# A change to a kernel

A Trainium2 kernel in raw Bass. Each change is traced through the code before it is run; then its result is given, and at the end why.

## The inputs

From the reference program:

~~~python
D_MODEL = 1024
BATCH = 1
SEQ = 256
DEPTH = 2
HEAD_DIM = 64
ROPE_THETA = 10000.0
RET_HEADS = 4
RET_DK = 64
RET_DV = 64
RET_CHUNK = 128
SWA_Q_HEADS = 6
SWA_KV_HEADS = 2
SWA_WINDOW = 128
SWA_BLOCK = 128
MLA_HEADS = 6
MLA_Q_RANK = 384
MLA_KV_RANK = 256
MLA_NOPE = 64
MLA_ROPE = 32
MLA_V = 64
MLA_BLOCK = 128
RET_W = RET_HEADS * RET_DV
SWA_W = SWA_Q_HEADS * HEAD_DIM
MLA_W = MLA_HEADS * MLA_V
D_MIX = RET_W + SWA_W + MLA_W
IN_SIZES = (
    RET_HEADS * RET_DK,
    RET_HEADS * RET_DK,
    RET_W,
    RET_W,
    SWA_Q_HEADS * HEAD_DIM,
    SWA_KV_HEADS * HEAD_DIM,
    SWA_KV_HEADS * HEAD_DIM,
    MLA_Q_RANK,
    MLA_KV_RANK,
    MLA_ROPE,
)
IN_COLS = sum(IN_SIZES)
N_EXPERTS = 16
N_GROUPS = 4
EXPERTS_PER_GROUP = N_EXPERTS // N_GROUPS
TOP_K = 2
D_EXPERT = 256
DEEPNORM_ALPHA = (2 * DEPTH) ** 0.25
DEEPNORM_BETA = (8 * DEPTH) ** -0.25
LN_EPS = 1e-5
RMS_EPS = 1e-6
NEG_INF = -1e30
DEPTH_2 = 1
N_ATTN_HEADS = 8
ATTN_WIDTH = N_ATTN_HEADS * HEAD_DIM
def setup_inputs(seed=0):
    out = dict(first_inputs(seed))
    for name, value in second_inputs(seed + 1).items():
        if name != "x":
            out[name + "_2"] = value
    return out
def setup_inputs(seed=0):
    import zlib
    import numpy as np
    out = dict(_drawn_inputs(seed))
    spreads = {}
    factors = {'ret_gn_w': 8.0,
     'swa_sinks': 8.0,
     'mla_q_norm_w': 5.343,
     'mla_kv_norm_w': 5.265,
     'norm1_g_2': 4.31,
     'conv_b_2': 6.33,
     'b_rg_2': 38.221,
     'b_ig_2': 32.626,
     'q_norm_g_2': 8.0,
     'k_norm_g_2': 8.0,
     'norm2_g_2': 9.439}
    for name, (base, spread) in spreads.items():
        noise = np.random.default_rng([zlib.crc32(name.encode()), seed]).standard_normal(out[name].shape)
        drawn = base * np.exp(spread * noise) if base else spread * noise
        out[name] = __import__('jax').numpy.asarray(drawn.astype(out[name].dtype))
    for name, factor in factors.items():
        out[name] = (out[name] * factor).astype(out[name].dtype)
    return out
~~~

## The kernel

This version passes the check below. Parts that the changes do not touch are left out, as marked.

~~~python
from contextlib import ExitStack
import numpy as np
import concourse.bass as bass
from concourse import mybir
P = 128
SEQ, D, NL = 256, 1024, 2
T = SEQ // P
KD = D // P
HD = 64
RET_H, SWA_H, SWA_KV, MLA_H = 4, 6, 2, 6
Q_RANK, KV_RANK, NOPE, ROPE_D, MLA_VD = 384, 256, 64, 32, 64
DQ = NOPE + ROPE_D
N_EXP, N_GRP, D_EXP = 16, 4, 256
PER_GRP = N_EXP // N_GRP
N_SLOT = N_GRP + 1
N_UNIT = N_SLOT * PER_GRP
# ... lines 17 to 33 left out
LAYER_JOBS = [
    ("xT0", 0), ("xT1", 1), ("xT2", 2), ("xT3", 3),
    ("lat0", 6), ("lat1", 7), ("lat2", 5),
    ("swa_v", 2), ("ret_q", 4), ("ret_k", 0), ("lat_ssq", 1),
    ("swa_q01", 3), ("swa_q2k", 2), ("ret_vg0", 4), ("ret_vg1", 0),
    ("ret_q_swap", 1), ("ret_k_swap", 3), ("mla_kr", 2),
    ("swa_s1_0", 6), ("swa_s1_1", 7), ("swa_s1_2", 5), ("swa_s0_0", 4), ("swa_s0_1", 0),
    ("mla_q0", 2), ("mla_q1", 1), ("mla_q2", 3),
    ("mla_k0", 6), ("mla_k1", 7), ("mla_k2", 5), ("mla_v0", 4), ("mla_v1", 0),
    ("mla_s1_0", 2), ("mla_s1_1", 1), ("mla_s1_2", 3), ("mla_s0_0", 6), ("mla_s0_1", 7),
    ("ret_s0", 5), ("ret_s1", 4), ("ret_s2", 0), ("ret_s3", 5),
    ("swa_pT0", 4), ("swa_pT1", 0), ("swa_pT2", 4), ("swa_pT3", 0), ("swa_pT4", 4), ("swa_pT5", 0),
    ("swa_o0", 6), ("swa_o1", 7), ("ret_o", 5), ("ret_oT", 4),
    ("mix0", 0), ("mix1", 1), ("mix2", 2), ("mix3", 3),
    ("mla_pT0", 6), ("mla_pT1", 4), ("mla_pT2", 6), ("mla_pT3", 4), ("mla_pT4", 6), ("mla_pT5", 4),
    ("mla_o0", 7), ("mla_o1", 5),
    ("x1T0", 6), ("x1T1", 7), ("x1T2", 5), ("x1T3", 4),
# ... lines 51 to 57 stand in the diff
FINAL_JOBS = [
    ("n1T0", 0), ("n1T1", 1), ("n1T2", 2), ("n1T3", 3),
    ("q0", 6), ("q1", 7), ("k0", 5), ("k1", 4),
    ("ssq0", 0), ("ssq1", 1), ("ssq2", 2), ("ssq3", 3),
    ("xl0", 0), ("z0", 6), ("z1", 7), ("z2", 5), ("z3", 4), ("xl1", 1), ("gl0", 2),
    ("sfx0", 3), ("sfx1", 0), ("sfx2", 1), ("sfx3", 2),
    ("z4", 6), ("z5", 7), ("z6", 5), ("z7", 4), ("gl1", 0),
    ("rg0", 1), ("rg1", 2), ("ig0", 3), ("ig1", 0), ("v0", 6),
    ("sfx4", 7), ("sfx5", 5), ("sfx6", 4), ("sfx7", 7), ("v1", 1),
    ("att0", 2), ("att1", 3),
    ("out0", 0), ("out1", 1), ("out2", 6), ("out3", 4),
    ("n2T0", 2), ("n2T1", 3), ("n2T2", 7), ("n2T3", 5),
    ("m0", 0), ("m1", 1), ("m2", 2), ("m3", 3),
    ("ff0", 6), ("ff1", 7),
]
UNIT_JOBS = ("lat0", "lat1", "lat2", "swa_v", "ret_q", "ret_k", "swa_q01", "swa_q2k")
UNIT_W = (256, 256, 192, 128, 256, 256, 256, 256, 256, 256)
UNITS_OF_SLOT = (4, 3, 3)
PROJ_PAIRS = (0, 512, 1536, 2048, 1024)
PROJ_JOBS = ("q0", "q1", "k0", "k1", "xl0", "xl1", "gl0", "gl1")
REPEATED = {"gu0": N_UNIT // 2, "gu1": N_UNIT // 2, "hT": N_UNIT, "sa0": 3, "sa1": 3,
# ... lines 79 to 101 stand in the diff
    front[N_UNIT - 1] = [("D", *STEPS[n][1:]) for n in (N_UNIT - 2, N_UNIT - 1)]
# ... lines 103 to 119 stand in the diff
BLOCK_KIND = {b: key for key, b in BLOCK_AT.items()}
BLOCKS = sorted(BLOCK_KIND)
def blocks_used():
    order = []
    for n in range(N_UNIT + 2):
        if n < N_UNIT and LAST_STEP[STEPS[n][1:]] == n:
            order.append(BLOCK_AT["A", *STEPS[n][1:]])
        if n >= 2 and LAST_STEP[STEPS[n - 2][1:]] == n - 2 and STEPS[n - 2][2] < PER_GRP - 1:
# ... lines 128 to 144 stand in the diff
    count, where = [0] * 8, {}
    for name, bank in jobs:
        where[name] = (bank, count[bank])
        count[bank] += REPEATED.get(name, 1)
    return where, count
def tables():
    pos = np.arange(SEQ, dtype=np.float32)
    row = np.arange(P)
    def rope_table(dim, first_row):
        half = dim // 2
        inv = (10000.0 ** (-np.arange(0, dim, 2, dtype=np.float32) / np.float32(dim))).astype(np.float32)
        ang = (pos[None, :] * inv[(row - first_row) % half][:, None]).astype(np.float32)
        sign = np.where((row - first_row) % dim < half, -1.0, 1.0)[:, None]
        return np.cos(ang.astype(np.float64)), np.sin(ang.astype(np.float64)) * sign
    def swap_table(dim):
        swap = np.zeros((P, P))
# ... lines 161 to 175 left out
    tie = np.zeros((PER_GRP, PER_GRP))
    for e in range(PER_GRP):
        tie[e, :e] = 1.0
    return {
# ... lines 180 to 190 left out
        "tie": np.broadcast_to(tie.reshape(1, -1), (P, PER_GRP * PER_GRP)),
        "ln_eps": np.full((P, 1), LN_EPS), "rms_eps": np.full((P, 1), RMS_EPS), "one": np.ones((P, 1)),
# ... lines 193 to 198 left out
    def __init__(self, eng, sem, start=0):
        self.eng, self.sem, self.start, self.n = eng, sem, start, 0
# ... lines 201 to 204 left out
def build(nc, a, out):
    ctx = ExitStack()
    with ctx:
        def sb(name, shape):
            return ctx.enter_context(nc.sbuf_tensor(name, shape, F32))
        def sem(name):
            return ctx.enter_context(nc.semaphore(name))
# ... lines 212 to 218 left out
        X = sb("X", [P, T, D])
        XT = region("XT", [P, KD, SEQ])
        LNB = sb("LNB", [P, 2, D])
        WA = region("WA", [P, 9472])
        WE = region("WE", [P, 12480])
        WB = region("WB", [P, KD * D])
        AC = region("AC", [P, 10240])
        small = sb("small", [P, 1440])
        UNIT = 2048
# ... lines 228 to 241 left out
        BH = [over(f"BH{p}", where, word, [P, UNIT]) for p, (where, word) in enumerate((
            ("AC", 0), ("AC", 2 * UNIT), ("WB", 0), ("WB", 2 * UNIT)))]
        BL = [over(f"BL{p}", where, word, [P, UNIT]) for p, (where, word) in enumerate((
            ("AC", UNIT), ("AC", 3 * UNIT), ("WB", UNIT), ("WB", 3 * UNIT)))]
        X1H, X1L = over("X1H", "AC", 0, [P, T, D]), over("X1L", "AC", UNIT, [P, T, D])
        SEL = over("SEL", "XT", 0, [P, T, N_SLOT * P])
        SELT = over("SELT", "WA", 4 * UNIT, [P, N_SLOT * SEQ])
        SMALL_W = P // 2
        XSA = over("XSA", "WA", 0, [P, 2, KD, 2 * P])
        XSB = over("XSB", "WA", 2 * UNIT, [P, 2, 2, KD, P])
        XSC = AC[:, 4 * UNIT:4 * UNIT + KD * SMALL_W].rearrange("p (k q) -> p k q", k=KD)
        Y = [over(f"Y{g}", "WA", g * UNIT, [P, 2, D]) for g in range(N_GRP)]
        YC = over("YC", "AC", 4 * UNIT, [P, 2, D // 2])
# ... lines 255 to 278 left out
        for s in range(2):
            ar = Arena(WE, s * E_SLOT)
            w_gu.append(ar.take(KD, 2 * D_EXP))
            w_dn.append(ar.take(D_EXP // P, D))
# ... lines 283 to 285 left out
        w_out = Arena(WB).take(KD, D)
# ... lines 287 to 313 left out
        conv_u, glT, rgT, igT, lruA = (ar.take(4, SEQ) for _ in range(5))
# ... lines 315 to 318 left out
        square_out = WB[:, 0:D], WA[:, 0:D]
        ln_square = WA[:, 0:D], AC[:, 0:D]
        centred = [WA[:, (1 + t) * D:(2 + t) * D] for t in range(T)], [XT[:, 4 * t:4 * t + 4, :].rearrange("p k n -> p (k n)") for t in range(T)]
# ... lines 322 to 338 left out
        gov, sg = ar.take(T, PER_GRP), ar.take(N_SLOT, PER_GRP)
# ... lines 340 to 350 left out
        tie = tb("tie").rearrange("p (a b) -> p a b", b=PER_GRP)
# ... lines 352 to 359 left out
        in_final, _ = place_jobs(FINAL_JOBS)
# ... lines 361 to 369 left out
        def read(name, l, m=0):
            bank, n = count_of(name, l)
            return psum_read[bank], n + m + 2
        def bank(name):
            return psum[(in_layer if name in in_layer else in_final)[name][0]]
# ... lines 375 to 386 left out
        blk_in = [sem(f"blk_in{s}") for s in range(N_RAW)]
        blk_high, blk_low = ([sem(f"blk_{n}{p}") for p in range(N_PAIR)] for n in ("high", "low"))
        blk_used = sem("blk_used")
        raw_free = sem("raw_free")
        x_ready = sem("x_ready")
        lat_squared, kr_turned = sem("lat_squared"), sem("kr_turned")
        rows_turned = sem("rows_turned")
        rstd_ready = sem("rstd_ready")
        ret_cos, ret_roped = sem("ret_cos"), sem("ret_roped")
        ret_gate_w, uq_turned = sem("ret_gate_w"), sem("uq_turned")
        maxed = {n: sem(f"{n}_maxed") for n in ("swa", "mla")}
        expd = {n: sem(f"{n}_expd") for n in ("swa", "mla")}
        normed = {n: sem(f"{n}_normed") for n in ("swa", "mla")}
        gn_squared, gn_var, gn_logged, gn_rooted, ret_out = (sem(n) for n in (
            "gn_squared", "gn_var", "gn_logged", "gn_rooted", "ret_out"))
        ln_mean, ln_squared, ln_centred, ln_logged, ln_rooted, x1_ready = (sem(n) for n in (
# ... lines 403 to 409 stand in the diff
        xt_high = sem("xt_high")
        hid_ready = sem("hid_ready")
        dve_moe, dve_fin, act_fin = sem("dve_moe"), sem("dve_fin"), sem("act_fin")
        proj_in = [sem(f"proj_in{s}") for s in range(2)]
        proj_high, proj_low = ([sem(f"proj_{n}{s}") for s in range(3)] for n in ("high", "low"))
        rms_rooted, rms_rows = sem("rms_rooted"), sem("rms_rows")
        qk_squared, qk_rstd_ok = sem("qk_squared"), sem("qk_rstd_ok")
        bd_zero, pad_zero, conv_done = sem("bd_zero"), sem("pad_zero"), sem("conv_done")
        consts2 = sem("consts2")
        log1pd, soft, masked_sp = sem("log1pd"), sem("soft"), sem("masked_sp")
        wexp, w_masked = sem("wexp"), sem("w_masked")
        lru_la, lru_at, lru_m2, lru_sq, gel_in, gel_t, lru_mix, sp_lam = (
            sem(n) for n in ("lru_la", "lru_at", "lru_m2", "lru_sq", "gel_in", "gel_t", "lru_mix", "sp_lam"))
        up_in, down_in = [sem(f"up_in{s}") for s in range(2)], [sem(f"down_in{s}") for s in range(2)]
        ff_used, relu_done, stored = sem("ff_used"), sem("relu_done"), sem("stored")
        def token(t):
# ... lines 426 to 433 left out
        def rounded(b, l):
            return blk_high[pair_of(b)], l * split_turns(b) + split_turn_of(b)
        def rested(b, l):
            return blk_low[pair_of(b)], l * split_turns(b) + split_turn_of(b)
        def done_with(b, l):
            kind, rank, j = BLOCK_KIND[b]
            n = LAST_STEP[rank, j]
            if kind == "B":
                return full(f"gu{n % 2}", l, n // 2)
            if b not in USED:
                jobs, m = SLOT_JOBS[STEPS[n][0]]
                return full(jobs[-1], l, m)
            return blk_used, l * len(USED) + USED.index(b) + 1
# ... lines 447 to 458 left out
        def _(sp):
            for t in range(T):
                sp.dma_start(X[:, t, :], a["x"][0, t * P:(t + 1) * P, :]).then_inc(x_in[t], 16)
            for l in range(NL):
# ... lines 463 to 492 left out
                def load_block(b):
                    kind, rank, j = BLOCK_KIND[b]
                    if b - N_RAW in BLOCKS:
                        sp.wait_ge(*(done_with if BLOCK_KIND[b - N_RAW][1] == SMALL_RANK else rested)(b - N_RAW, l))
                    e = bass.ds(group_of[rank] * PER_GRP + j, 1)
                    if kind == "D":
                        src = a["exp_w_down"][bass.ds(l, 1), e].rearrange("o e (c p) n -> p (o e c) n", p=P)
                        dst = raw[b % N_RAW].rearrange("p (c n) -> p c n", c=2)
                    else:
                        rows = slice(0, KD // 2) if kind == "A" else slice(KD // 2, KD)
# ... lines 503 to 510 left out
                for b in BLOCKS:
                    rank = BLOCK_KIND[b][1]
                    if rank not in group_of:
                        group_of[rank] = sp.value_load(ranked_group[0:1, rank:rank + 1], min_val=0, max_val=N_GRP - 1)
                    load_block(b)
            w2 = a["w_in_2"][0].rearrange("(p k) n -> p k n", k=KD)
            for p, col in enumerate(PROJ_PAIRS):
                if p < 2:
                    sp.wait_ge(*rested(BLOCK_AT["BD"[p], LAST_RANK, PER_GRP - 1], NL - 1))
# ... lines 520 to 560 left out
        def _(pool):
# ... lines 562 to 564 left out
            for l in range(NL):
# ... lines 566 to 587 left out
                for n, (src, name) in enumerate(((ret_qT, "ret_q"), (ret_kT, "ret_k"))):
# ... lines 589 to 597 left out
            with nc.allow_non_contiguous_dma(reason="small vectors"):
                for n, name in enumerate(("w_rg_2", "w_ig_2")):
# ... lines 600 to 634 left out
        def _(act):
# ... lines 636 to 646 left out
            def high_up(slot, raw):
                nc.scalar.copy(WH_up[slot], raw).then_inc(high_made[slot], 1)
            def high_down(slot, s, loaded, n):
                act.wait_ge(loaded[s], n * 16)
                nc.scalar.copy(WH_dn[slot], w_dn[s]).then_inc(high_made[slot], 1)
            act.wait_ge(raw0_in, 16)
            act.dma_start(tab[:, P:], a["tables"][:, P:]).then_inc(tab_in, 16)
            def high_proj(u):
# ... lines 655 to 657 left out
                if u < 2:
                    act.wait_ge(*(rested, done_with)[u](BLOCK_AT["D", LAST_RANK, PER_GRP - 3], NL - 1))
# ... lines 660 to 663 left out
                nc.scalar.copy(PH[u % 3][:, :, :], raw_proj(u)).then_inc(proj_high[u % 3], 1)
            def deviations(l, which):
                for t in range(T):
# ... lines 667 to 671 left out
                    nc.scalar.activation(lrs[:, t, :], lrs[:, t, :], ACT.Ln, bias=tb("ln_eps"), scale=1.0 / D).then_inc(ln_logged, 1)
                    act.wait_ge(ln_logged, n)
                    nc.scalar.activation(lrs[:, t, :], lrs[:, t, :], ACT.Exp, scale=-0.5).then_inc(ln_rooted, 1)
            def exp_and_ln():
                nc.scalar.preload_act_table_set("natural_log_exp_and_others")
            for l in range(NL):
                def high_unit(u):
                    if u == 0:
                        act.wait_ge(raw0_in, (l + 1) * 16)
                    elif u % 2 == 0 or u == 1:
                        s = u // 2 % 2
                        loads = ((1, 3, 4), (4, 11))[s][u // 4]
                        act.wait_ge(raw_in[s], l * (RAW_DMAS[s] * 16) + loads * 16)
                    if u >= 3:
                        act.wait_ge(*full(UNIT_JOBS[u - 3], l))
                    nc.scalar.copy(QH[u % 3][:, :, 0:UNIT_W[u]], raw_unit(u)).then_inc(unit_high[u % 3], 1)
# ... lines 688 to 695 stand in the diff
                    act.wait_ge(*full(f"xT{n}", l))
                    nc.scalar.copy(XTH[:, 2 * n:2 * n + 2, :], bank(f"xT{n}")[:, :]).then_inc(xt_high, 1)
                high_unit(1)
                high_unit(2)
                turn = slice(NOPE, P)
                for n, w in ((0, 512), (1, 512), (2, 256)):
                    act.wait_ge(*full(f"lat{n}", l))
                    nc.scalar.activation(lat_sq[:, 2 * n:2 * n + w // SEQ, :], bank(f"lat{n}")[:, 0:w],
                                         ACT.Square).then_inc(lat_squared, 1)
                    high_unit(3 + n)
                act.wait_ge(*full("swa_v", l))
                nc.scalar.copy(swa_v, bank("swa_v")[:, 0:T * P]).then_inc(*took("swa_v"))
                high_unit(6)
                act.wait_ge(*full("ret_q", l))
                nc.scalar.copy(ret_qT, bank("ret_q")[:, :]).then_inc(*took("ret_q"))
                high_unit(7)
                act.wait_ge(*full("ret_k", l))
                nc.scalar.copy(ret_kT, bank("ret_k")[:, :]).then_inc(*took("ret_k"))
# ... lines 714 to 716 left out
                if l == 0:
                    nc.scalar.copy(before_r[:, :], tb("before"))
                    nc.scalar.copy(ones_r[:, :], ones).then_inc(counts_in, 1)
# ... lines 720 to 730 left out
                nc.scalar.copy(swa_kT, bank("swa_q2k")[:, SEQ:2 * SEQ]).then_inc(*took("swa_q2k"))
                for t in range(T):
                    act.wait_ge(*full(f"ret_vg{t}", l))
                    nc.scalar.copy(ret_v[:, t, :], bank(f"ret_vg{t}")[:, 0:256])
                    nc.scalar.activation(ret_g[:, t, :], bank(f"ret_vg{t}")[:, 256:512], ACT.Silu).then_inc(*took(f"ret_vg{t}"))
                act.wait_ge(*full("mla_kr", l))
                nc.scalar.copy(mla_kT[turn, :, :], spread(bank("mla_kr")[turn, 0:SEQ], 1, [P - NOPE, MLA_H, SEQ])).then_inc(*took("mla_kr"))
                exp_and_ln()
                softmax_exp("swa", l, swa_p1, swa_p0, 1.0)
                for n in range(3):
                    act.wait_ge(*full(f"mla_k{n}", l))
                    nc.scalar.copy(mla_kT[0:NOPE, 2 * n:2 * n + 2, :], bank(f"mla_k{n}")[0:NOPE, :]).then_inc(*took(f"mla_k{n}"))
                for t in range(T):
                    act.wait_ge(*full(f"mla_v{t}", l))
                    nc.scalar.copy(mla_v[:, t, :], bank(f"mla_v{t}")[:, 0:MLA_H * MLA_VD]).then_inc(*took(f"mla_v{t}"))
                for h in range(0, 6, 2):
                    act.wait_ge(*full(f"swa_pT{h}", l))
                    nc.scalar.copy(swa_pT[:, h, :], bank(f"swa_pT{h}")[:, 0:3 * P]).then_inc(*took(f"swa_pT{h}"))
                act.wait_ge(*full("swa_o0", l))
                nc.scalar.copy(XT[:, 2:4, :], bank("swa_o0")[:, :]).then_inc(*took("swa_o0"))
                act.wait_ge(*full("swa_o1", l))
                nc.scalar.copy(XT[:, 4, :], bank("swa_o1")[:, 0:SEQ]).then_inc(*took("swa_o1"))
# ... lines 753 to 760 left out
                nc.scalar.copy(XT[:, 0:2, :], bank("ret_oT")[:, :]).then_inc(*took("ret_oT"))
                for h in range(0, 6, 2):
                    act.wait_ge(*full(f"mla_pT{h}", l))
                    nc.scalar.copy(mla_pT[:, h, :], bank(f"mla_pT{h}")[:, 0:3 * P]).then_inc(*took(f"mla_pT{h}"))
                act.wait_ge(*full("mla_o0", l))
                nc.scalar.copy(XT[:, 5:7, :], bank("mla_o0")[:, :]).then_inc(*took("mla_o0"))
                act.wait_ge(*full("mla_o1", l))
                nc.scalar.copy(XT[:, 7, :], bank("mla_o1")[:, 0:SEQ]).then_inc(*took("mla_o1"))
                deviations(l, 0)
                def high_rows(t):
                    act.wait_ge(x1_ready, l * T + t + 1)
                    nc.scalar.copy(X1H[:, t, :], X[:, t, :]).then_inc(rows_high, 1)
                def features_of(n):
                    act.wait_ge(*full(f"x1T{n}", l))
                    nc.scalar.copy(XT[:, 4 * (n % 2):4 * (n % 2) + 4, token(n // 2)], bank(f"x1T{n}")[:, :]).then_inc(*took(f"x1T{n}"))
                for n in range(2):
                    features_of(n)
                high_rows(0)
                features_of(2)
                high_rows(1)
                act.wait_ge(*full("router", l))
                nc.scalar.activation(sc, bank("router")[:, 0:2 * N_EXP], ACT.Exp, scale=-1.0).then_inc(*took("router"))
                def selection_T(n):
                    act.wait_ge(*full(f"selT{n}", l))
                    nc.scalar.copy(SELT[:, n * 512:(n + 1) * 512], bank(f"selT{n}")[:, :]).then_inc(*took(f"selT{n}"))
                for k in range(KD):
                    act.wait_ge(*full(f"ga{k}", l))
                    nc.scalar.copy(XSA[:, 0, k, :], bank(f"ga{k}")[:, 0:2 * P]).then_inc(gathered, 1)
# ... lines 789 to 797 stand in the diff
                def gate_of(n):
                    job, w = f"gu{n % 2}", P if STEPS[n][0] == SMALL else D_EXP
                    act.wait_ge(*full(job, l, n // 2))
                    nc.scalar.activation(hsig[n % 2][:, 0:w], bank(job)[:, 0:w], ACT.Silu).then_inc(silu_done, 1)
                def hidden_high(n):
                    act.wait_ge(*full("hT", l, n))
                    if STEPS[n][0] == SMALL:
                        nc.scalar.copy(small_hid[n % 2], bank("hT")[:, 0:P]).then_inc(*took("hT"))
                    else:
                        nc.scalar.copy(HTH[n % 2][:, :], bank("hT")[:, 0:2 * P]).then_inc(hid_high, 1)
                def slot_high(slot):
                    jobs, m = SLOT_JOBS[slot]
                    for half, job in enumerate(jobs):
                        act.wait_ge(*full(job, l, m))
                        dst = YC[:, 0, :] if slot == SMALL else Y[slot][:, 0, half * 512:(half + 1) * 512]
                        nc.scalar.copy(dst, bank(job)[:, :]).then_inc(y_high, 1)
                for n in range(N_UNIT):
                    for key in SPLIT_FRONT[n]:
                        high_block(*key)
                    gate_of(n)
                    for key in SPLIT_BEHIND[n]:
                        high_block(*key)
                    if n >= 1:
                        hidden_high(n - 1)
                    if n >= 2 and STEPS[n - 2][2] == PER_GRP - 1:
                        slot_high(STEPS[n - 2][0])
                hidden_high(N_UNIT - 1)
# ... lines 825 to 828 left out
                slot_high(STEPS[-1][0])
# ... lines 830 to 833 left out
            def rms_rows_of(n):
                for t in range(T):
                    r, half = rss[:, t:t + 1], rss_half[:, t:t + 1]
                    if n == 0:
                        act.wait_ge(x_ready, NL * T + t + 1)
                        link(nc.scalar.activation(square_out[n], X[:, t, :], ACT.Square, scale=D ** -0.5, accum_out=r))
                        link(nc.scalar.activation(r, r, ACT.Ln, bias=tb("rms_eps")))
                    else:
                        act.wait_ge(*read(f"out{2 * t}", NL))
                        link(nc.scalar.activation(square_out[n][:, 0:512], X[:, t, 0:512], ACT.Square, scale=D ** -0.5, accum_out=half))
                        link(nc.scalar.activation(half, half, ACT.Identity, bias=tb("rms_eps")))
                        act.wait_ge(*read(f"out{2 * t + 1}", NL))
                        link(nc.scalar.activation(square_out[n][:, 0:512], X[:, t, 512:D], ACT.Square, scale=D ** -0.5, accum_out=r))
# ... lines 847 to 860 left out
            for n, name in enumerate(("q0", "q1", "k0", "k1")):
# ... lines 862 to 873 left out
            def recurrent_input(n):
# ... lines 875 to 879 left out
                nc.scalar.copy(xl_pad[:, 2 * n:2 * n + 2, CONV - 1:], bank(job)[:, :].rearrange("p (a b) -> p a b", b=SEQ)
                               ).then_inc(*took(job))
            def gate_input(n):
                act.wait_ge(*full(f"gl{n}", NL))
                nc.scalar.copy(glT[:, 2 * n:2 * n + 2, :], bank(f"gl{n}")[:, :]).then_inc(*took(f"gl{n}"))
            def copy_values(t):
                act.wait_ge(*full(f"v{t}", NL))
                nc.scalar.copy(st_v[:, t, :], bank(f"v{t}")[:, :]).then_inc(*took(f"v{t}"))
            def softplus_rests(heads):
# ... lines 889 to 895 left out
                for h in heads:
                    nc.scalar.activation(stW[:, h, :], stW[:, h, :], ACT.Ln, bias=tb("one")).then_inc(log1pd, 1)
# ... lines 898 to 913 left out
            for n, (dst, b) in enumerate(((rgT, brg), (igT, big))):
# ... lines 915 to 933 left out
            for n in range(2):
                act.wait_ge(*full(f"att{n}", NL))
                nc.scalar.copy(XT[:, 2 * n:2 * n + 2, :], bank(f"att{n}")[:, :]).then_inc(*took(f"att{n}"))
# ... lines 937 to 966 left out
        def _(pe):
            def product(dst, pairs, first=True, last=True):
                for n, (lhsT, rhs) in enumerate(pairs):
                    ins = nc.tensor.matmul(dst, lhsT, rhs, start=first and n == 0, stop=last and n == len(pairs) - 1)
# ... lines 971 to 975 left out
            def split_features(slot, cols):
                parts = []
                for k in range(KD):
                    high, low = WH_up[slot][:, k, cols], WL_up[slot][:, k, cols]
                    parts += [(high, XTH[:, k, :]), (high, XTL[:, k, :]), (low, XTH[:, k, :])]
                return parts
            def split_product(dst, slot, cols, ready=None):
                parts = split_features(slot, cols)
# ... lines 984 to 988 left out
            def split_down(slot, n, s, names, l, first, last):
# ... lines 990 to 992 left out
                for c in range(2):
                    high, low = HIDH[s][:, c, token(n // 2)], HIDL[s][:, c, token(n // 2)]
                    parts += [(high, WH_dn[slot][:, c, cols]), (high, WL_dn[slot][:, c, cols]), (low, WH_dn[slot][:, c, cols])]
                ins = product(bank(names[n])[:, :], parts, first, last)
                if last:
                    ins.then_inc(*made(names[n]))
                return ins
            def keep_warm(job, l, n):
                pe.wait_ge(*free(job, l))
                for _ in range(n):
                    nc.tensor.matmul(bank(job)[:, 0:P], ident, ident, start=True, stop=True)
            def transpose_rows(prefix, src, l, ready, n_ready, spare, n_warm):
                for t in range(T):
                    keep_warm(spare, l, n_warm[t])
                    pe.wait_ge(ready, n_ready + (t + 1))
                    for n in range(4):
# ... lines 1009 to 1011 left out
                        for k in (2 * n, 2 * n + 1):
                            c = (k % 2) * SEQ + t * P
                            ins = nc.tensor.transpose(bank(name)[:, c:c + P], src[:, t, k:D:KD], ident)
# ... lines 1015 to 1031 left out
            def scores(name, kq, l):
# ... lines 1033 to 1042 left out
                for n, heads in enumerate((range(4), range(4, 6))):
# ... lines 1044 to 1053 left out
            for l in range(NL):
# ... lines 1055 to 1075 left out
                keep_warm("lat0", l, 6 if l else 20)
# ... lines 1077 to 1164 left out
                def mix_part(n, chunks, first, last):
                    cols = slice((n % 2) * 512, (n % 2 + 1) * 512)
                    return product(bank(f"mix{n}")[:, :], [(XT[:, k, token(n // 2)], w_out[:, k, cols]) for k in chunks], first, last)
# ... lines 1168 to 1192 left out
                def features_of(t):
                    pe.wait_ge(x1_ready, l * T + t + 1)
                    for n in (2 * t, 2 * t + 1):
                        job = f"x1T{n}"
                        pe.wait_ge(*free(job, l))
                        for k in range(4):
                            ins = nc.tensor.transpose(tile_of(job, k, P), X[:, t, 4 * (n % 2) + k:D:KD], ident)
                        ins.then_inc(*made(job))
                def router_part(t, half):
                    pe.wait_ge(*read(f"x1T{2 * t + half}", l))
                    return product(tile_of("router", t, N_EXP), [(XT[:, k, token(t)], router[:, k, :])
                                                                 for k in range(4 * half, 4 * half + 4)], half == 0, half == 1)
                features_of(0)
                keep_warm("router", l, 10)
                pe.wait_ge(router_in, 32)
                router_part(0, 0)
                features_of(1)
                router_part(0, 1)
# ... lines 1211 to 1217 stand in the diff
                ranks, first_tile, second_tile = bank("rank"), gsel_r[:, 0:N_GRP], gsel_r[:, N_GRP:2 * N_GRP]
                both = ranks[:, N_GRP:3 * N_GRP].rearrange("p (a b) -> p a b", a=2)
                nc.tensor.matmul(ranks[:, 0:N_GRP], before_r[:, :], first_tile, start=True, stop=True)
                nc.tensor.matmul(both, ones_r[:, :], spread(first_tile, 1, [P, 2, N_GRP]), start=True, stop=False)
                nc.tensor.matmul(ranks[:, N_GRP:2 * N_GRP], before_r[:, :], second_tile, start=False, stop=False)
                nc.tensor.matmul(ranks[:, 2 * N_GRP:3 * N_GRP], ones_r[:, :], second_tile, start=False, stop=True).then_inc(*made("rank"))
                keep_warm("ga0", l, 11)
                pe.wait_ge(rows_low, (l + 1) * T)
                pe.wait_ge(sel_made, (l + 1) * T)
                def gather(dst, k, cols):
                    return product(dst, [pair for t in range(T) for pair in (
                        (X1H[:, t, k * P:(k + 1) * P], SEL[:, t, cols]), (X1L[:, t, k * P:(k + 1) * P], SEL[:, t, cols]))])
                def selection_T(n, block, i):
                    return nc.tensor.transpose(tile_of(f"selT{n}", block, P), SEL[:, i % 2, (i // 2) * P:(i // 2 + 1) * P].bitcast(F32), ident)
                def slot_gates(g):
                    at = 2 * P + g * PER_GRP
                    return product(bank("selT2")[:, at:at + PER_GRP], [
# ... lines 1235 to 1237 left out
                for k in range(KD):
                    pe.wait_ge(*free(f"ga{k}", l))
                    gather(bank(f"ga{k}")[:, 0:2 * P], k, slice(0, 2 * P)).then_inc(*made(f"ga{k}"))
                for i in range(4):
                    ins = selection_T(0, i, i)
                ins.then_inc(*made("selT0"))
                for k in range(KD):
                    pe.wait_ge(*free(f"gb{k}", l))
                    gather(bank(f"gb{k}")[:, 0:2 * P + SMALL_W], k, slice(2 * P, 4 * P + SMALL_W)).then_inc(*made(f"gb{k}"))
                    if k < 4:
                        ins = selection_T(1, k, 4 + k)
                        if k == 3:
                            ins.then_inc(*made("selT1"))
                            pe.wait_ge(gates_ready, l + 1)
                    else:
                        ins = slot_gates(k - 4)
                for i in range(2):
                    selection_T(2, i, 8 + i)
                slot_gates(SMALL).then_inc(*made("selT2"))
                def unit_up(n):
# ... lines 1258 to 1266 stand in the diff
                            pe.wait_ge(*on_raw(b, l))
                            rows = raw[b % N_RAW].rearrange("p (k u c q) -> p k c u q", k=KD // 2, u=2, c=2)
                        else:
                            pe.wait_ge(*rested(b, l))
                            high, low = (w[pair_of(b)][:, :].rearrange("p (k n) -> p k n", k=KD // 2) for w in (BH, BL))
                        for k in range(KD // 2):
# ... lines 1273 to 1278 stand in the diff
                            else:
                                xh, xl = (XSA[:, x, kk, slot * P:(slot + 1) * P] if slot < 2 else XSB[:, slot - 2, x, kk, :]
                                          for x in range(2))
                                ins = product(bank(job)[:, :], [(xh, high[:, k, :]), (xh, low[:, k, :]), (xl, high[:, k, :])], first, end)
                        if part == 0 and last:
                            ins.then_inc(blk_used, 1)
                    ins.then_inc(*made(job))
                def hidden_T(n):
                    pe.wait_ge(*free("hT", l, n))
                    pe.wait_ge(*read(f"gu{n % 2}", l, n // 2))
                    for c in range(1 if STEPS[n][0] == SMALL else 2):
                        ins = nc.tensor.transpose(tile_of("hT", c, P), hsig[n % 2][:, c * P:(c + 1) * P], ident)
                    ins.then_inc(*made("hT"))
                def unit_down(n):
                    slot, rank, j = STEPS[n]
                    jobs, m = SLOT_JOBS[slot]
                    b, first, end = BLOCK_AT["D", rank, j], j == 0, j == PER_GRP - 1
                    pe.wait_ge(*(on_raw if slot == SMALL else rested)(b, l))
# ... lines 1297 to 1300 left out
                    if slot == SMALL:
# ... lines 1302 to 1308 left out
                    else:
                        high, low = (w[pair_of(b)][:, :].rearrange("p (c n) -> p c n", c=2) for w in (BH, BL))
                        for half, job in enumerate(jobs):
# ... lines 1312 to 1318 left out
                    if not end and LAST_STEP[rank, j] == n:
                        ins.then_inc(blk_used, 1)
                def scatter(n, slots, first=False, last=False):
                    t, half = n // 2, n % 2
                    pairs = []
                    for g in slots:
                        to = SELT[:, g * SEQ + t * P:g * SEQ + (t + 1) * P]
                        if g == SMALL:
# ... lines 1327 to 1330 left out
                    ins = product(bank(f"y{n}")[:, :], pairs, first, last)
                    if last:
                        ins.then_inc(*made(f"y{n}"))
                for n in range(N_UNIT):
# ... lines 1335 to 1341 left out
                early, late = (0, 1, SMALL, 2), (3,)
                for slot in early:
                    jobs, m = SLOT_JOBS[slot]
# ... lines 1345 to 1349 left out
                hidden_T(N_UNIT - 1)
                unit_down(N_UNIT - 2)
# ... lines 1352 to 1354 left out
                unit_down(N_UNIT - 1)
                for n in range(4):
                    if n < 2:
                        pe.wait_ge(*read(f"sa{n}", l, 2))
                    scatter(n, late, last=True)
            l = NL
            transpose_rows("n1T", xn, l, rms_rows, 0, "q0", (32, 2))
            keep_warm("q0", l, 4)
# ... lines 1363 to 1376 left out
            def gates():
                pe.wait_ge(bd_in, 64)
                pe.wait_ge(conv_done, 2)
                for n, pre in enumerate(("rg", "ig")):
# ... lines 1381 to 1392 left out
            def values(t):
                pe.wait_ge(*free(f"v{t}", l))
                for u in (8, 9):
                    unit_ready(u)
                    ins = product(tile_of(f"v{t}", u - 8), [pair for k in range(KD) for pair in (
                        (XTH[:, k, token(t)], PH[u % 3][:, k, :]), (XTH[:, k, token(t)], PL[u % 3][:, k, :]),
                        (XTL[:, k, token(t)], PH[u % 3][:, k, :]))])
                ins.then_inc(*made(f"v{t}"))
# ... lines 1401 to 1413 left out
            def out_part(n, chunks, first, last):
                ins = product(bank(f"out{n}")[:, :], [
                    ((XT if k < 4 else lruH)[:, k % 4, token(n // 2)], w_out[:, k, (n % 2) * 512:(n % 2 + 1) * 512])
                    for k in chunks], first, last)
                if last:
# ... lines 1419 to 1437 left out
            values(0)
            for h in range(ST_GROUP, ST_H):
                suffix_of(h)
            values(1)
# ... lines 1442 to 1463 left out
            keep_warm("ff0", l, 2)
# ... lines 1465 to 1470 left out
            def chunk_down(m, s, first=False, last=False):
                pe.wait_ge(low_made[2 + s], unit(m))
                pe.wait_ge(hid_ready, hidden(2 * m + s))
                for n in range(4):
                    ins = split_down(2 + s, n, s, ("m0", "m1", "m2", "m3"), l, first, last)
                if not last:
# ... lines 1477 to 1485 left out
            chunk_down(N_CHUNK // 2 - 1, 1, last=True)
        @block.vector
        def _(dve):
            v = nc.vector
            def layer_norm(l, link, which, jobs, loaded, done):
                base = l * 4 + (which - 1) * T
                def summed(t):
# ... lines 1493 to 1500 left out
                    v.tensor_scalar(minus_mean[:, t, :], row_sum[:, t, 0:1], row_sum[:, t, 1:2], -1.0 / D, ALU.add, ALU.mult
# ... lines 1502 to 1519 left out
            def softmax_scores(name, l, p1, p0, mask):
# ... lines 1521 to 1525 left out
                for n, (h0, k) in enumerate(((0, 4), (4, 2))):
# ... lines 1527 to 1559 left out
            def low_up(slot, raw, n):
                dve.wait_ge(high_made[slot], n)
                v.tensor_tensor(WL_up[slot], raw, WH_up[slot].bitcast(F32), ALU.subtract).then_inc(low_made[slot], 1)
            def low_down(slot, s, n):
                dve.wait_ge(high_made[slot], n)
                v.tensor_tensor(WL_dn[slot], w_dn[s], WH_dn[slot].bitcast(F32), ALU.subtract).then_inc(low_made[slot], 1)
# ... lines 1566 to 1576 left out
            for l in range(NL):
# ... lines 1578 to 1605 left out
                for n, (dst, job) in enumerate(((ret_qT, "ret_q_swap"), (ret_kT, "ret_k_swap"))):
# ... lines 1607 to 1641 left out
                def low_block(*key):
                    b = BLOCK_AT[key]
                    dve.wait_ge(*rounded(b, l))
                    v.tensor_tensor(BL[pair_of(b)][:, :], raw[b % N_RAW], BH[pair_of(b)][:, :].bitcast(F32), ALU.subtract
                                    ).then_inc(blk_low[pair_of(b)], 1)
# ... lines 1647 to 1650 left out
                for half in range(2):
                    at = N_GRP * P + half * SMALL_W
                    ins = v.tensor_scalar(column[:, at:at + SMALL_W], tb("place")[:, 0:SMALL_W], float(N_GRP * P), None, ALU.add)
# ... lines 1654 to 1670 left out
                def beaten_by(val, n, buf1, buf2, dst, limit=None, chosen=None):
# ... lines 1672 to 1677 left out
                    if limit is not None:
# ... lines 1679 to 1682 left out
                dve.wait_ge(*full("rank", l))
                ranks = bank("rank")[:, 0:2 * N_GRP].rearrange("p (t g) -> p t g", t=T)
                link(v.tensor_tensor(sizes, bank("rank")[:, 2 * N_GRP:3 * N_GRP], tb("lower_first"), ALU.add))
# ... lines 1686 to 1688 left out
                v.scalar_tensor_tensor(place_of, spread(first_at, 1, [P, T, N_GRP]), float(P), ranks, ALU.mult, ALU.add
                                       ).then_inc(*took("rank"))
                dve.wait_ge(*read("rank", l))
# ... lines 1692 to 1700 left out
                for k in range(KD):
                    dve.wait_ge(gathered, l * 2 * KD + k + 1)
                    v.tensor_tensor(XSA[:, 1, k, :], bank(f"ga{k}")[:, 0:2 * P], XSA[:, 0, k, :].bitcast(F32), ALU.subtract
                                    ).then_inc(*took(f"ga{k}"))
# ... lines 1705 to 1711 left out
                v.tensor_tensor(gov, gov, spread(gden, 2, [P, T, PER_GRP]), ALU.mult).then_inc(gates_ready, 1)
                for k in range(KD):
                    dve.wait_ge(gathered, l * 2 * KD + KD + k + 1)
                    v.tensor_tensor(XSB[:, :, 1, k, :], bank(f"gb{k}")[:, 0:2 * P].rearrange("p (g q) -> p g q", g=2),
                                    XSB[:, :, 0, k, :].bitcast(F32), ALU.subtract).then_inc(*took(f"gb{k}"))
                    if k == 5:
                        low_block("A", 0, 0)
                dve.wait_ge(*full("selT2", l))
                v.tensor_copy(SELT[:, SMALL * SEQ:N_SLOT * SEQ], bank("selT2")[:, 0:SEQ])
                v.tensor_copy(sg.rearrange("p g e -> p (g e)"), bank("selT2")[:, SEQ:SEQ + N_UNIT]).then_inc(*took("selT2"))
                low_block("B", 0, 0)
                def gated(n):
                    slot, _, j = STEPS[n]
                    job, w = f"gu{n % 2}", P if slot == SMALL else D_EXP
                    if n == 0:
                        dve.wait_ge(*read("selT2", l))
                    dve.wait_ge(silu_done, l * N_UNIT + n + 1)
                    h = hsig[n % 2][:, 0:w]
                    v.scalar_tensor_tensor(h, h, sg[:, slot, j:j + 1], bank(job)[:, w:2 * w], ALU.mult, ALU.mult).then_inc(*took(job))
                def hidden_low(n):
                    if STEPS[n][0] == SMALL:
                        return
                    dve.wait_ge(hid_high, l * wide_steps(N_UNIT) + wide_steps(n + 1))
                    v.tensor_tensor(HTL[n % 2][:, :], bank("hT")[:, 0:2 * P], HTH[n % 2][:, :].bitcast(F32), ALU.subtract
                                    ).then_inc(*took("hT"))
                def slot_low(slot):
                    jobs, _ = SLOT_JOBS[slot]
                    done = [s for s, _, j in STEPS if j == PER_GRP - 1]
                    n = sum(len(SLOT_JOBS[s][0]) for s in done[:done.index(slot)])
                    for half, job in enumerate(jobs):
                        dve.wait_ge(y_high, l * (2 * N_SLOT - 1) + n + half + 1)
                        y = YC[:, :, :] if slot == SMALL else Y[slot][:, :, half * 512:(half + 1) * 512]
                        v.tensor_tensor(y[:, 1, :], bank(job)[:, :], y[:, 0, :].bitcast(F32), ALU.subtract).then_inc(*took(job))
                for n in range(N_UNIT):
                    for key in SPLIT_FRONT[n]:
                        low_block(*key)
                    if n + 1 == N_UNIT:
                        dve.wait_ge(*rested(BLOCK_AT["D", LAST_RANK, PER_GRP - 1], l))
                        v.memset(marks[:, 10 + 2 * T + l:11 + 2 * T + l], 0.0).then_inc(raw_free, 1)
                    gated(n)
                    for key in SPLIT_BEHIND[n]:
                        low_block(*key)
                    if n >= 1:
                        hidden_low(n - 1)
                    if n >= 2 and STEPS[n - 2][2] == PER_GRP - 1:
                        slot_low(STEPS[n - 2][0])
                hidden_low(N_UNIT - 1)
                if l == NL - 1:
                    low_proj(0)
                    dve.wait_ge(*done_with(BLOCK_AT["B", LAST_RANK, PER_GRP - 1], l))
                    low_proj(1)
                slot_low(STEPS[-1][0])
# ... lines 1764 to 1802 left out
            for n, (dst, gain, job) in enumerate(((st_qT, qg2, "q0"), (st_qT, qg2, "q1"), (st_kT, kg2, "k0"), (st_kT, kg2, "k1"))):
# ... lines 1804 to 1896 left out
def kernel(**inputs):
# ... lines 1898 to 1901 left out
    arrays["in_tables"] = np.ascontiguousarray(np.concatenate(list(tables().values()), axis=1).astype(np.float32))
    aps = {n[3:]: nc.dram_tensor(n, v.shape, mybir.dt.from_np(v.dtype), kind="ExternalInput").ap() for n, v in arrays.items()}
    out = nc.dram_tensor("out", (1, SEQ, D), F32, kind="ExternalOutput").ap()
# ... lines 1905 to 1907 left out
~~~

## The check

Each version is built for the chip and then run in the instruction-level simulator with its race detector on. The run must end, and the outputs must be finite and agree with the reference within bounds. A version can fail by a data race, a semaphore race, a deadlock, NaN or inf, wrong values, a read of memory that it has not written, or a refusal by the build. The simulator fills memory that was never written with NaN and refuses most reads of bytes that still belong to an earlier tile. The race detector takes semaphore waits and drains, with what follows from them, as order. Queue order serves between TensorE's matmuls and transposes, except in the row-tile case below; on another engine it does not order a compute instruction's write after an earlier compute instruction's read, whatever the distance. It also counts as data races, when nothing orders them, two engines on one PSUM bank and 32-partition quadrant, reads included; two matmuls from different row tiles of one tiling mode into one bank and quadrant; and two Pool instructions in which different Q7 cores both read or both write the same 16 partitions, the cores being counted from each operand's start partition. A wait on an engine's compute instruction covers its earlier compute instructions. Most reads of SBUF or PSUM bytes last written under another tensor's name are refused, padding included.

## Change 1, to the kernel above

~~~diff
--- before.py
+++ after.py
@@ -51,7 +51,7 @@
     ("router", 0), ("rank", 1),
     ("ga0", 2), ("ga1", 3), ("ga2", 5), ("ga3", 6), ("ga4", 1), ("ga5", 2), ("ga6", 3), ("ga7", 5),
     ("gb0", 6), ("gb1", 1), ("gb2", 2), ("gb3", 3), ("gb4", 5), ("gb5", 6), ("gb6", 1), ("gb7", 2),
-    ("selT0", 7), ("selT1", 0), ("selT2", 4),
+    ("selT0", 4), ("selT1", 0), ("selT2", 7),
     ("gu0", 4), ("gu1", 0), ("hT", 1), ("sc", 5), ("sa0", 2), ("sa1", 3), ("sb0", 6), ("sb1", 7),
     ("y0", 6), ("y1", 7), ("y2", 5), ("y3", 4),
 ]
@@ -79,23 +79,20 @@
             "ff0": N_CHUNK // 2, "ff1": N_CHUNK // 2}
 N_PAIR, N_RAW = 4, 6
 SMALL = N_SLOT - 1
-STEPS = ([(slot, rank, j) for j in range(PER_GRP) for slot, rank in ((0, 0), (1, 0), (SMALL, 3))]
+STEPS = ([(slot, rank, j) for j in range(PER_GRP) for slot, rank in ((SMALL, 3), (0, 0), (1, 0))]
          + [(slot, rank, j) for slot, rank in ((2, 1), (3, 2)) for j in range(PER_GRP)])
 LAST_STEP = {(rank, j): n for n, (_, rank, j) in enumerate(STEPS)}
 LAST_RANK = STEPS[-1][1]
 SLOT_JOBS = {0: (("sa0", "sa1"), 0), 1: (("sb0", "sb1"), 0), SMALL: (("sc",), 0), 2: (("sa0", "sa1"), 1), 3: (("sa0", "sa1"), 2)}
 SMALL_RANK = 3
-FIRST_BLOCK = FIRST_SPLIT = 2
+FIRST_BLOCK = 2
 def split_schedule():
     front, behind = {n: [] for n in range(-1, N_UNIT)}, {n: [] for n in range(N_UNIT)}
-    front[-1], behind[0] = [("A", 0, 0), ("B", 0, 0)], [("D", 0, 0)]
-    for j in range(1, PER_GRP):
+    for j in range(PER_GRP):
         front[3 * j - 1] = [("A", 0, j), ("B", 0, j)]
-        if j < PER_GRP - 1:
-            behind[3 * j - 1] = [("D", 0, j)]
+        behind[3 * j + 1] = [("D", 0, j)]
     one = 3 * PER_GRP
-    front[one - 2], behind[one - 2], front[one - 1] = [("A", 1, 0)], [("D", 0, PER_GRP - 1)], [("B", 1, 0)]
-    for n in range(one, N_UNIT - 1):
+    for n in range(one - 1, N_UNIT - 1):
         front[n] = [(kind, *STEPS[n + 1][1:]) for kind in "AB"]
         if n > one:
             behind[n] = [("D", *STEPS[n - 1][1:])]
@@ -103,17 +100,12 @@
     return front, behind
 SPLIT_FRONT, SPLIT_BEHIND = split_schedule()
 def expert_blocks():
-    order = list(SPLIT_FRONT[-1])
-    for n in range(N_UNIT):
-        order += SPLIT_FRONT[n]
-        j = (n + 1) // 3
-        if n == 3 * PER_GRP - 1:
-            order += [("D", SMALL_RANK, PER_GRP - 1)]
-        last = n + 1 == 3 * (PER_GRP - 1)
-        order += [] if last else SPLIT_BEHIND[n]
-        if n == 0 or n < 3 * PER_GRP - 1 and n % 3 == 2:
-            order += [("D", SMALL_RANK, j - 1)] if j else []
-            order += [("A", SMALL_RANK, j), ("B", SMALL_RANK, j)]
+    order = []
+    for j in range(PER_GRP):
+        for kind in "ABD":
+            order += [(kind, SMALL_RANK, j), (kind, 0, j)]
+    for n in range(3 * PER_GRP - 1, N_UNIT):
+        order += SPLIT_FRONT[n] + SPLIT_BEHIND[n]
     assert len(set(order)) == len(order) == 3 * N_EXP, len(order)
     return {key: FIRST_BLOCK + i for i, key in enumerate(order)}
 BLOCK_AT = expert_blocks()
@@ -128,17 +120,33 @@
             order.append(BLOCK_AT["D", *STEPS[n - 2][1:]])
     return order
 USED = blocks_used()
-SPLIT_AT = {b: FIRST_SPLIT + i for i, b in enumerate(b for b in BLOCKS if BLOCK_KIND[b][1] != SMALL_RANK)}
+SPLITS = [BLOCK_AT[key] for n in range(-1, N_UNIT) for key in SPLIT_FRONT[n] + SPLIT_BEHIND.get(n, [])]
+def pair_turns():
+    held, turns = [None] * N_PAIR, {}
+    count = [0] * N_PAIR
+    def last_use(b):
+        if b is None:
+            return -1, 0
+        kind, rank, j = BLOCK_KIND[b]
+        n = LAST_STEP[rank, j]
+        return (n + 2, 2) if kind == "D" else (n, "AB".index(kind))
+    for b in SPLITS:
+        p = min(range(N_PAIR), key=lambda p: last_use(held[p]))
+        count[p] += 1
+        turns[b] = p, count[p], held[p]
+        held[p] = b
+    return turns, count
+PAIR_TURN, PAIR_TURNS = pair_turns()
 def turn_of(b):
     return sum(1 for c in BLOCKS if c % N_RAW == b % N_RAW and c <= b)
 def raw_turns(b):
     return sum(1 for c in BLOCKS if c % N_RAW == b % N_RAW)
 def split_turn_of(b):
-    return sum(1 for c in SPLIT_AT.values() if c % N_PAIR == SPLIT_AT[b] % N_PAIR and c <= SPLIT_AT[b])
+    return PAIR_TURN[b][1]
 def split_turns(b):
-    return sum(1 for c in SPLIT_AT.values() if c % N_PAIR == SPLIT_AT[b] % N_PAIR)
+    return PAIR_TURNS[pair_of(b)]
 def pair_of(b):
-    return SPLIT_AT[b] % N_PAIR
+    return PAIR_TURN[b][0]
 def wide_steps(n):
     return sum(1 for slot, _, _ in STEPS[:n] if slot != SMALL)
 def place_jobs(jobs):
@@ -403,7 +411,7 @@
             "ln_mean", "ln_squared", "ln_centred", "ln_logged", "ln_rooted", "x1_ready"))
         rows_high, rows_low, gsel_ready, sel_made, gates_ready, order_ready = (sem(n) for n in (
             "rows_high", "rows_low", "gsel_ready", "sel_made", "gates_ready", "order_ready"))
-        counts_in = sem("counts_in")
+        counts_in, small_gathered = sem("counts_in"), sem("small_gathered")
         gathered, silu_done, hid_high, y_high = (sem(n) for n in ("gathered", "silu_done", "hid_high", "y_high"))
         dve_link = sem("dve_link")
         high_made, low_made = ([sem(f"{n}_made{s}") for s in range(4)] for n in ("high", "low"))
@@ -688,8 +696,9 @@
                 def high_block(*key):
                     b = BLOCK_AT[key]
                     act.wait_ge(*on_raw(b, l))
-                    if split_turn_of(b) > 1:
-                        act.wait_ge(*done_with(next(c for c in SPLIT_AT if SPLIT_AT[c] == SPLIT_AT[b] - N_PAIR), l))
+                    _, _, was = PAIR_TURN[b]
+                    if was is not None:
+                        act.wait_ge(*done_with(was, l))
                     nc.scalar.copy(BH[pair_of(b)][:, :], raw[b % N_RAW]).then_inc(blk_high[pair_of(b)], 1)
                 high_unit(0)
                 for n in range(4):
@@ -789,9 +798,9 @@
                 selection_T(0)
                 for k in range(KD):
                     act.wait_ge(*full(f"gb{k}", l))
-                    nc.scalar.copy(XSC[:, k, :], bank(f"gb{k}")[:, 2 * P:2 * P + SMALL_W])
+                    nc.scalar.copy(XSC[:, k, :], bank(f"gb{k}")[:, 2 * P:2 * P + SMALL_W]).then_inc(small_gathered, 1)
                     nc.scalar.copy(XSB[:, :, 0, k, :], bank(f"gb{k}")[:, 0:2 * P].rearrange("p (g q) -> p g q", g=2)).then_inc(gathered, 1)
-                    if k == 3:
+                    if k == 4:
                         high_block("A", 0, 0)
                 selection_T(1)
                 high_block("B", 0, 0)
@@ -1211,7 +1220,7 @@
                 for half in range(2):
                     ins = router_part(1, half)
                 ins.then_inc(*made("router"))
-                keep_warm("rank", l, 12)
+                keep_warm("rank", l, 6)
                 pe.wait_ge(*free("rank", l))
                 pe.wait_ge(gsel_ready, l + 1)
                 pe.wait_ge(counts_in, 1)
@@ -1258,9 +1267,9 @@
                     slot, rank, j = STEPS[n]
                     job, last = f"gu{n % 2}", LAST_STEP[rank, j] == n
                     pe.wait_ge(*free(job, l, n // 2))
-                    if n in (0, 2):
+                    if n in (1, 3 * PER_GRP):
                         for k in range(KD):
-                            pe.wait_ge(*read(f"g{'ab'[n // 2]}{k}", l))
+                            pe.wait_ge(*read(f"{'ga' if n == 1 else 'gb'}{k}", l))
                     for part, kind in enumerate("AB"):
                         b = BLOCK_AT[kind, rank, j]
                         if slot == SMALL:
@@ -1273,6 +1282,8 @@
                             kk = 4 * part + k
                             first, end = kk == 0, kk == KD - 1
                             if slot == SMALL:
+                                if n == 0:
+                                    pe.wait_ge(small_gathered, l * KD + kk + 1)
                                 for c in range(2):
                                     ins = nc.tensor.matmul(bank(job)[c * HD:(c + 1) * HD, 0:2 * P], XSC[:, kk, :], rows[:, k, c],
                                                            start=first, stop=end)
~~~

### Trace

1. Hunks in order.
 - LAYER_JOBS: selT0 moves from bank 7 to 4, selT2 from 4 to 7.
 - STEPS: the small slot now comes first in each triple. FIRST_SPLIT is gone. `split_schedule` puts D(0,j) behind step 3j+1.
 - `expert_blocks`: new numbering, hence new raw slots (b mod 6).
 - SPLIT_AT is replaced by SPLITS, `pair_turns`, PAIR_TURN and PAIR_TURNS, which choose the BH/BL pair.
 - New semaphore `small_gathered`.
 - `high_block` waits for the pair's previous holder.
 - The gb loop on ACT: XSC copies increment `small_gathered`; block A(0,0) is rounded at k == 4 instead of 3.
 - keep_warm("rank") goes from 12 to 6.
 - `unit_up`: waits for ga at n = 1 and for gb at n = 12; small step 0 waits on `small_gathered`.

2. Banks. Bank 4 now runs x1T3, selT0, gu0; bank 7 runs x1T1, selT2, sb1. `place_jobs` counts in list order, and PE issues selT0 before gu0 and selT2 before sb1. unit_up(0) has `pe.wait_ge(*free(job, l, n // 2))`, which covers the readout of selT0. DVE reads selT2 in bank 7, and gated(0) has `dve.wait_ge(*read("selT2", l))`. Each bank has one user at a time, so this hunk holds.

3. Steps by hand, N_UNIT = 20. n=0 small, 1 slot 0, 2 slot 1, up to n=11 slot 1 with j=3; 12 to 15 are rank 1, 16 to 19 rank 2. LAST_STEP is 3j for small, 3j+2 for rank 0. Fronts: A,B(0,j) at -1, 2, 5, 8; then 11 to 18 give A,B for steps 12 to 19. D(0,j) sits behind 1, 4, 7, 10; D(1,0) behind 13, up to D(2,1) behind 18, and the last two in front[19]. Each D is split before its unit_down, two steps after its up.

4. Numbers. Blocks 2 to 25: A3,A0,B3,B0,D3,D0 for each j. Blocks 26 to 49: 2+2+3*6+2 = 24. Total 48, as the assert asks. Raw slots: A3 in 2, A0 in 3, B3 in 4, B0 in 5, D3 in 0, D0 in 1.

5. Can the load stream deadlock? Block 8 (A3, j=1) waits for done_with(2), the use of A by unit_up(0). That needs block 2, loaded earlier. Block 9 waits for rested(3), from the preloop split. Block 12 waits for done_with(6), unit_down(0); up(1) and up(2) before it need blocks 3 and 5. Block 13 waits for rested(7), behind step 1. A middle one: block 26 waits for rested(20)? Block 20 is A3 with j=3, so it is done_with(20), unit_up(9), needing 20. No cycle in these. The first-use guards of raw slots are in left-out lines.

6. USED order against increments. For n=0: A3; n=2: A(0,0), then D3; n=3: A3 j=1. unit_up increments for part 0 on the last step, unit_down for a last non-end step, in the same sequence. done_with for a rank 0 D with j=3 resolves to LAST_STEP 11, slot 1, `sb1`. The counts agree.

7. `small_gathered`: eight increments a layer, all by ACT. PE waits for l*8+kk+1, thus 1..8 in layer 0 and 9..16 in layer 1. XSC is read by no one else before n = 0. At n = 9 the last read of XSC is followed by YC over the same AC words 8192 on; YC is written after the `sc` product is full, which PE finishes later. That overlap is ordered.

8. XSA is needed first at n=1, after the waits on ga0..7; XSB at n=12, after the gb waits. Both are placed before the matmuls that read them.

9. Pair choice, run by hand. SPLITS starts with A(0,0). `held` is four Nones, and last_use(None) is (-1, 0) for each, so `min(range(N_PAIR), ...)` returns p = 0. B(0,0) then gets p = 1, D(0,0) p = 2, A(0,1) p = 3. Formerly FIRST_SPLIT = 2 put A(0,0) on pair 2 and B(0,0) on pair 3, both in WB.

10. What are the bytes of pair 0? BH[0] is `("AC", 0)` with 2048 words, BL[0] is AC from 2048. `X1H, X1L = over("X1H", "AC", 0, ...), over("X1L", "AC", UNIT, ...)` are [P, 2, 1024], so exactly the same words. The diff leaves both definitions alone. Pair 1 is AC 4096 to 8191, clear of them.

11. Is X1H still in use when A(0,0) is rounded? ACT runs `high_block("A", 0, 0)` at k == 4 of the gb loop. Its waits are on_raw(3) and, since `was` is None, nothing else. The latest PE completion ACT knows is `full("gb4", l)`. The gathers gb5, gb6 and gb7 come later on PE, and each reads `X1H[:, t, k * P:(k + 1) * P]` and X1L.

12. Does anything make the write wait for them? gb5 reuses bank 6 after gb0, gb6 bank 1 after gb1, gb7 bank 2 after gb2; those waits hold PE for readouts, not ACT for PE. The raw load of block 3 cannot be seen to depend on gb7; its own first-use wait is left out, but the load was meant to be ready by mid-gather, and `full("gb5")` comes only in the next ACT iteration, behind this copy. If the load did wait for gb7, ACT would be stuck before reading gb4, while PE's next needs only gb2; no printed line suggests such a wait.

13. The same on DVE: `if k == 5: low_block("A", 0, 0)` writes BL[0] = X1L. DVE has by then waited for `gathered` through k = 5, so full(gb5), but gb6 and gb7 still read X1L unordered. Engines run independently and order comes only from semaphores, as the Trainium skill's architecture page says, so neither write is ordered after these reads.

14. Should the copy land first, the gather would read bytes named BH0 in place of X1H, with wrong values besides. Both are consequences of the same missing order.

15. Remaining places. Later holders wait for done_with(was): D(0,0) takes pair 2 in WB, free since the mix. keep_warm at 6 only shortens idle matmuls. Semaphore turn counts per pair come from the final `count`, consistent across layers.

16. Weighing: the numbering and bank swap hold. The allocator's tie at `None` moves the first split block onto AC 0, where gb5 to gb7 still read X1H and X1L. The unordered ACT write against PE reads exists in every layer and on every schedule. A refused read under another name is possible only where the write lands first. The forecast is a data race.

Verdict before the run: it fails with a data race (chance of passing: 4 in 100).

### Result

The version read memory that it had not written, or went out of bounds.

~~~text
RuntimeError: Attempt to read data for sbuf tensor X1H_79 (id: 45) accessed memory that's potentially conflicting with
  - BH0_71 (line 225, 
~~~

## Trying a fix

Steps 9 to 11 and 14 found it: X1H_79 is the gather's operand, and BH0_71 is pair 0, which A(0,0) overwrote early. The message is cut after "line 225". Only A(0,0) and B(0,0) precede the gathers' end, so pair 0 must be picked last.

~~~diff
--- before.py
+++ after.py
@@ -132,5 +132,5 @@
         return (n + 2, 2) if kind == "D" else (n, "AB".index(kind))
     for b in SPLITS:
-        p = min(range(N_PAIR), key=lambda p: last_use(held[p]))
+        p = min((1, 2, 3, 0), key=lambda p: last_use(held[p]))
         count[p] += 1
         turns[b] = p, count[p], held[p]
~~~

A(0,0), B(0,0), D(0,0) and A(0,1) take pairs 1, 2, 3 and 0. Pair 0 is written after full("gu1"), behind every gather. Only the None tie changes; B(2,3) and D(2,1) end on pairs 2 and 3 as in the passing kernel, which likely suits the projection's unchanged waits. The risks are an unseen user of AC 4096 to 8191 and a hidden second fault; passing is likelier than not. Chance of passing: 77 in 100.

The patched version passed the check.

The run confirms that the built version passes; it was not run on a chip. The patch cures the fault and gives up no part of the change. "Only A(0,0) and B(0,0) precede the gathers' end" is false: ACT rounds B(0,0) after its gb loop, which has waited for `full("gb7", l)`, the last gather. So "pair 0 must be picked last" is false too: for the gathers it is enough that pair 0 is not picked first. "likely suits the projection's unchanged waits" is a guess at left-out lines, and the run did not test that tail placement alone. No other printed place needs mending.

## Why change 1 failed

The check refuses most reads of SBUF or PSUM bytes last written under another tensor's name, and that rule decides the case. An empty holder adds no wait in `high_block`, so, as the code stands, only the choice of pair keeps the first split block, A(0,0), off rows that the gathers still read.

Before the change, `FIRST_SPLIT = 2` put A(0,0) and B(0,0) in `WB`; pair 0 went first to D(0,0), behind step 0, whose `gu0` PE issues after the gathers.

A chip could be harmed: the Trainium skill's architecture page says engines run in parallel and synchronize only through semaphores, so a gather could take expert weights for rows.

The trace in hindsight. Steps 9 to 13 reached the cause; the class was wrong. Step 14 even names the outcome, that the gather "would read bytes named BH0 in place of X1H", but counts it as a mere consequence, although the check refuses such a read outright. Step 16 called the refusal "possible only where the write lands first" and ranked it second, without timing it. The printed code does not settle which comes first, so both classes stood open; the run reached the refusal.

Step 12 also errs: "ACT would be stuck before reading gb4". The two gb4 copies stand before `if k == 4`, so ACT has issued them already. Its conclusion, that no printed wait protects the gathers, holds.

To carry over. When a fixed buffer rotation becomes a chooser with ties, work out which buffer the first item gets and who still uses the memory under it, since an empty holder brings no wait. If the overlay bears another tensor's name, weigh a refused read beside the race.
